# A change to a kernel

A Trainium2 kernel in raw Bass. Each change is traced through the code before it is run; then its result is given, and at the end why.

## The inputs

From the reference program:

~~~python
D_MODEL = 1024
BATCH = 1
SEQ = 512
DEPTH = 1
HEAD_DIM = 64
A_Q_HEADS = 8
A_KV_HEADS = 2
A_WINDOW = 128
B_GROUPS = ((128, 1), (512, 4), (2048, 16))
B_HEADS_PER_GROUP = 8
A_WIDTH = A_Q_HEADS * HEAD_DIM
B_WIDTH = B_HEADS_PER_GROUP * HEAD_DIM
N_BRANCHES = 2
N_BUCKETS = 32
MAX_DISTANCE = 1024
REL_HEADS = A_Q_HEADS + len(B_GROUPS) * B_HEADS_PER_GROUP
PROJ_SIZES = (A_WIDTH, A_KV_HEADS * HEAD_DIM, A_KV_HEADS * HEAD_DIM,
              len(B_GROUPS) * B_WIDTH, len(B_GROUPS) * B_WIDTH, len(B_GROUPS) * B_WIDTH,
              A_WIDTH, B_WIDTH, N_BRANCHES * D_MODEL)
IN_WIDTH = sum(PROJ_SIZES)
EPS = 1e-6
NEG_INF = -1e30
DEPTH_2 = 2
D_MIX = D_MODEL
A_HEADS = 4
A_WIDTH_2 = A_HEADS * HEAD_DIM
A_CHUNK = 128
B_HEADS = 8
B_DK = 64
B_DV = 64
B_WIDTH_2 = B_HEADS * B_DV
B_CONV = 4
B_CHUNK = 64
C_HEADS = 4
C_DK = 32
C_DV = 64
C_KEY = C_HEADS * C_DK
C_WIDTH = C_HEADS * C_DV
C_RANK = 16
C_TAU = 16.0
C_CHUNK = 64
D_FF = 2816
EPS_2 = 1e-5
def setup_inputs(seed=0):
    out = dict(first_inputs(seed))
    for name, value in second_inputs(seed + 1).items():
        if name != "x":
            out[name + "_2"] = value
    return out
def setup_inputs(seed=0):
    import zlib
    import numpy as np
    out = dict(_drawn_inputs(seed))
    spreads = {}
    factors = {'norm_gain': 8.0,
     'q_norm_a': 8.0,
     'k_norm_a': 8.0,
     'q_norm_b': 8.0,
     'k_norm_b': 8.0,
     'sink_a': 8.0,
     'b_merge': 8.0,
     'sgu_ln_g_2': 8.0,
     'sgu_ln_b_2': 58.326,
     'sgu_b_2': 3.52,
     'gdn_norm_g_2': 2.719,
     'gla_gate_up_2': 3.661,
     'gla_gate_b_2': 8.0,
     'gla_norm_g_2': 5.053}
    for name, (base, spread) in spreads.items():
        noise = np.random.default_rng([zlib.crc32(name.encode()), seed]).standard_normal(out[name].shape)
        drawn = base * np.exp(spread * noise) if base else spread * noise
        out[name] = jnp.asarray(drawn.astype(out[name].dtype))
    for name, factor in factors.items():
        out[name] = (out[name] * factor).astype(out[name].dtype)
    return out
~~~

## The kernel

This version passes the check below. Parts that the changes do not touch are left out, as marked.

~~~python
from contextlib import ExitStack
import numpy as np
import concourse.bass as bass
from concourse import mybir
F32 = mybir.dt.float32
F32R = mybir.dt.float32r
ALU = mybir.AluOpType
ACT = mybir.ActivationFunctionType
AXX = mybir.AxisListType.X
P = 128
TOK = 512
D = 1024
KT = D // P
DFF = 2816
FT = DFF // P
LAYERS = 2
ALPHA = (2.0 * LAYERS) ** 0.25
# ... lines 18 to 22 left out
UP = 2 * FT // 2
DOWN = 2 * KT
INP = 14
OUTP = KT // 2
PER = 2 * UP + 2 * DOWN + INP + OUTP
OFF_UP1, OFF_DN1 = 0, UP
OFF_IN = UP + DOWN
OFF_OUT = OFF_IN + INP
# ... lines 31 to 36 stand in the diff
ORDER = (0, 2, 1, 3)
VW = (128, 256, 256, 256)
PROJ = 22
GATE0 = PROJ
# ... lines 41 to 64 left out
def slots():
    steps = [(6, 7), (8, 9), (10, 11)] + [(12 + 3 * i, 13 + 3 * i, 14 + 3 * i) for i in range(13)]
    share, last = {}, {0: -5, 1: -5, 2: -4, 3: -3, 4: -2, 5: -1}
    for n, tiles in enumerate(steps):
# ... lines 69 to 100 left out
def const_columns():
    at, parts = {}, []
# ... lines 103 to 136 left out
PK_LN, PK_CONV, PK_GN, PK_LAN, PK_ALOG, PK_DT, PK_GB, PK_UP = 0, 48, 96, 97, 98, 99, 100, 104
# ... lines 138 to 142 left out
SIGNALS = {
    "mean_matrix_set": "1 / D is written",
    "apart_pe": "nobody waits for these three: such an increment stands between a wait and",
    "apart_dve": "an instruction that is to carry no wait of its own",
    "apart_pool": "(the same, on GpSimd)",
    "columns_set": "VectorE has set the constant columns",
    "consts_in": "constants",
    "bias_consts_in": "constants of the bias rows",
    "x_in": "the input",
    "rel_in": "relative position table",
    "first_params_in": "first block's parameters",
    "layer_params_in": "a layer's parameters",
    "spatial_params_in": "a layer's spatial gating parameters",
    "stored": "the output is in DRAM",
# ... lines 157 to 173 stand in the diff
    "conv_first": "first tap (ScalarE)",
    "conv_tap": "a further tap (VectorE)",
    "conv_silu": "silu of two tiles",
    "head_square": "squares of a tile",
    "head_ms": "each head's mean square",
    "head_std": "root",
    "head_rstd": "reciprocal",
    "head_normed": "normed tile",
    "gla_logits": "gate logits",
    "gla_pe": "TensorE: scores, keys by token, state increments, outputs",
    "gla_gate_act": "ScalarE: steps of the gates",
# ... lines 185 to 269 left out
def program(nc, stream, pk, sg, consts, bias_consts, rel, p1, x_in, out):
    with ExitStack() as ctx:
# ... lines 272 to 275 left out
        def sb(name, kb, shape, dt=F32):
            return nc.alloc_sbuf_tensor_at(name, shape, dt, offset=OFS + int(kb * K1))
# ... lines 278 to 282 left out
        xh = sb("xh", 64, [P, KT, TOK], F32R)
        xl = sb("xl", 80, [P, KT, TOK], F32R)
        hh = sb("hh", 96, [P, FT, TOK], F32R)
        hl = sb("hl", 140, [P, FT, TOK], F32R)
        silu_t = sb("sg_t", 184, [P, 2, TOK])
# ... lines 288 to 296 stand in the diff
        qT, kT, vT = qkv[:, 0:4, :], qkv[:, 4:8, :], qkv[:, 8:12, :]
        kN = sb("kN", 120, [P, PAIRS, NCH, CH])
        vN = sb("vN", 128, [P, PAIRS, NCH, CH])
# ... lines 300 to 328 left out
        oA = sb("oA", 128, [P, 2, TOK])
        stat = sb("stat", 132, [P, 4, 6])
        mv = sb("mv", 132.125, [P, 4, 2])
# ... lines 332 to 342 stand in the diff
        vg = sb("vg", 112, [P, 4, TOK])
        bias_wide = sb("btw", 120, [P, 8, 384])
        group_out = sb("og", 132, [P, 4, 4, TOK])
# ... lines 346 to 368 left out
        def C(name):
            a, w = CONST_AT[name]
            return const[:, a:a + w]
        sel = C("sel").rearrange("p (a b) -> p a b", a=PAIRS)
        seln = C("seln").rearrange("p (a b) -> p a b", a=2)
        def bc(v, n=NCH):
            return v.unsqueeze(1).to_broadcast([P, n, v.shape[1]])
        def col(v):
            return v.unsqueeze(2).to_broadcast([P, v.shape[1], CH])
        def chunks(v):
            return v.rearrange("p (c t) -> p c t", t=CH)
# ... lines 380 to 387 stand in the diff
        def n_evac(l, p, off):
            n = (min(off, OFF_DN1) + (max(off - OFF_IN, 0) if off <= OFF_DN2 else OFF_DN2 - OFF_IN)) // 2
            if p:
                n += max(min(off, OFF_IN) - OFF_DN1, 0) // 2 + max(off - OFF_DN2, 0) // 2
            return l * (E0_PER + p * 2 * KT) + BASE_E + n
        def c_no(l, off):
            return l * PER + BASE + off
        def eps_col(name):
            k = ("eps_ln", "eps2", "eps_l2").index(name)
            return cols[:, k:k + 1]
        IN_ROWS, IN_CQK, IN_CV, IN_AU, IN_AV, IN_CR, IN_Z = range(6, 13)
        def in_products_pe(l, pe, chunk_t, chunk_n, ready):
            te = nc.tensor
            for j in range(INP):
                pe.wait_ge(evac[j % 2], n_evac(l, j % 2, OFF_IN) + j // 2)
# ... lines 403 to 408 left out
                if j == IN_CQK:
                    pe.wait_ge(evac[0], n_evac(l, 0, OFF_IN) + IN_ROWS // 2 + 1)
                    te.matmul(ps[:, 4, :], params[64:80, PK_UP:PK_UP + P], rows[64:80, :], start=True, stop=True).then_inc(s["gla_logits"], 1)
# ... lines 412 to 420 left out
        def in_products_act(l, act, round_chunk):
# ... lines 422 to 424 left out
            for j in range(INP):
                p = j % 2
                n = c_no(l, OFF_IN) + j
                act.wait_ge(s["chunk_used"], n + 1)
                if j in into:
# ... lines 430 to 434 left out
                    ac.activation(dst[:, :, :], src, fn).then_inc(evac[p], 1)
                if j < 6:
                    for k in range(2):
                        t = 2 * j + k
                        ac.activation(qkv[:, t, :], ps[:, 2 * p + k, :], ACT.Copy, scale=params[:, PK_CONV + 4 * t + 3:PK_CONV + 4 * t + 4]).then_inc(s["conv_first"], 1)
# ... lines 440 to 456 left out
                if j == IN_CR:
                    act.wait_ge(s["spatial_dve"], l * 16 + 8)
                    ac.activation(sgt[:, :], mv[:, :, 1], ACT.Sqrt, bias=eps_col("eps2")).then_inc(s["spatial_std"], 1)
        def gates_act(l, act):
            ac = nc.scalar
            act.wait_ge(s["gla_logits"], l + 1)
            ac.activation(la[:, :], ps[:, 4, :], ACT.Abs, bias=params[:, PK_GB:PK_GB + 1]).then_inc(s["gla_gate_act"], 1)
            act.wait_ge(evac[0], n_evac(l, 0, OFF_IN) + IN_ROWS // 2 + 1)
# ... lines 465 to 560 left out
        def norm_squares(act, tiles, n0, first=False, t0=0):
# ... lines 562 to 565 left out
        def norm_roots(act, tiles, n0, scale, eps, first=False, t0=0):
# ... lines 567 to 577 left out
        def heads_norm_pe(pe, n_tiles, n0, first=False):
# ... lines 579 to 584 left out
        def heads_norm_dve(dve, tiles, factors, n0, then=None, first=False):
# ... lines 586 to 787 left out
        def mixer_pool(l, pool):
            gp = nc.gpsimd
# ... lines 790 to 816 left out
        def mixer_dve(l, dve):
# ... lines 818 to 891 left out
            def by_token(v):
                return v[:, :, :].rearrange("p c a -> p a c").unsqueeze(3).to_broadcast([P, PAIRS, NCH, CH])
# ... lines 894 to 912 left out
            for c in range(NCH):
# ... lines 914 to 916 left out
                ve.tensor_tensor(unew[:, :, :], u_own[:, :, c, :], ps[:, 0, 0:256].rearrange("p (a t) -> p a t", t=CH), ALU.add).then_inc(s["rec_unew"], 1)
# ... lines 918 to 924 left out
                ve.tensor_tensor(state[:, (c + 1) % 2], tmp[:, 0, 0:256].rearrange("p (a t) -> p a t", t=CH), ps[:, 3, 0:256].rearrange("p (a t) -> p a t", t=CH),
                                 ALU.add).then_inc(s["rec_state"], 1)
# ... lines 927 to 932 left out
        def own(v, r):
# ... lines 934 to 950 left out
        def rest(pool, n, p):
            pool.wait_ge(s["chunk_hi"], n + 1)
            pool.wait_ge(s["chunk_lo"], n)
            nc.gpsimd.tensor_tensor(wl[:, p, :], raw[:, p, :], wh[:, p, :].bitcast(F32), ALU.subtract).then_inc(s["chunk_lo"], 1)
        def block1_pool(pool):
            gp = nc.gpsimd
            pool.dma_start(rel_table[0:32, :], rel).then_inc(s["rel_in"], 16)
            pool.dma_start(params1[:, :], p1).then_inc(s["first_params_in"], 16)
            for k in range(KT):
                pool.wait_ge(s["h_tile_hi"], k + 1)
                gp.tensor_tensor(xl[:, k, :], h_new[:, k % 4, :], xh[:, k, :].bitcast(F32), ALU.subtract).then_inc(s["h_tile_lo"], 1)
# ... lines 962 to 976 left out
            for pr in range(PAIRS):
                pool.wait_ge(s["y_weighted"], 4 * pr + 4)
                gp.tensor_tensor(group_out[:, 1, pr, :], group_out[:, 1, pr, :], group_out[:, 2, pr, :], ALU.add).then_inc(s["y_sum"], 1)
                pool.wait_ge(s["y_sum"], 2 * pr + 1)
                gp.tensor_tensor(group_out[:, 1, pr, :], group_out[:, 1, pr, :], group_out[:, 3, pr, :], ALU.add).then_inc(s["y_sum"], 1)
                for b in range(2):
                    k = 2 * pr + b
                    pool.wait_ge(s["y_hi"], k + 1)
                    gp.tensor_tensor(yl[:, 4 * b + pr, :], group_out[:, b, pr, :], yh[:, 4 * b + pr, :].bitcast(F32), ALU.subtract).then_inc(s["y_lo"], 1)
            for f in range(4):
                pool.wait_ge(s["merge_hi"], f + 1)
# ... lines 988 to 994 stand in the diff
            def first_chunk(p):
                act.wait_ge(landed[p], 16)
                ac.activation(wh[:, p, :], raw[:, p, :], ACT.Copy).then_inc(s["chunk_hi"], 1)
            act.wait_ge(s["x_in"], 16)
            for k in range(KT):
                if k >= 4:
                    act.wait_ge(s["ms_x"], k - 3)
                ac.activation(bsq[:, X_SLOT[k % 4], :], x[:, k, :], ACT.Square).then_inc(s["sq_x"], 1)
# ... lines 1003 to 1005 left out
            ac.activation(bsq[:, 2, :], ps[:, 5, :], ACT.Sqrt, bias=eps_col("eps_l2")).then_inc(s["rms_x"], 1)
            first_chunk(1)
            for k in range(KT):
                act.wait_ge(s["h_tile"], k + 1)
                ac.activation(xh[:, k, :], h_new[:, k % 4, :], ACT.Copy).then_inc(s["h_tile_hi"], 1)
            def copy_out(j):
                c, t = divmod(j, 2)
                kind, a = tile_kind(j)
                act.wait_ge(s["chunk_used"] if t else s["tile_done"], c + 1)
                src = ps[:, j % 2, :]
                if kind == "v":
                    w, col = VW[ORDER[a // 4]], v_col(a)
                    ac.activation(vg[:, 2 * t:2 * t + 2, col:col + w], src[:, 0:2 * w].rearrange("p (a b) -> p a b", a=2), ACT.Copy).then_inc(s["tile_copied"], 1)
                elif kind == "z":
                    if a == 6:
                        act.wait_ge(s["qk_normed"], len(QK))
                    ac.activation(gate_tile(a), src, ACT.Copy).then_inc(s["tile_copied"], 1)
                else:
# ... lines 1024 to 1026 left out
                    if kind == "q":
                        ac.activation(back(bsq[:, m % 2, :]), tiled(src, r), ACT.Square).then_inc(s["qk_square"], 1)
                        ac.activation(back(qg[:, q_slot(a), :]), tiled(src, r), ACT.Copy).then_inc(s["tile_copied"], 1)
                    else:
                        ac.activation(own(bsq[:, m % 2, :], r), view(src, r), ACT.Square).then_inc(s["qk_square"], 1)
                        ac.activation(own(kg[:, k_slot(a), :], r), view(src, r), ACT.Copy).then_inc(s["tile_copied"], 1)
            def roots(i):
                for m in (2 * i, 2 * i + 1):
# ... lines 1035 to 1037 left out
                    ac.activation(bsq[:, 2 + m % 2, :], ps[:, 2 + m % 2, :], ACT.Sqrt, bias=eps_col("eps_l2")).then_inc(s["qk_std"], 1)
# ... lines 1039 to 1060 left out
            for g in range(4):
                act.wait_ge(s["stat_ps"], g + 1)
                ac.activation(tiled(stat_rows[0:8, g, :], VIEW[g]), back(ps[0:8, 2 + g, :]), ACT.Copy).then_inc(s["stat_max"], 1)
# ... lines 1064 to 1070 left out
            ac.activation(shared[0:8, 0, :], shared[0:8, 0, :], ACT.Exp, bias=params1[0:8, P1_SINK:P1_SINK + 1]).then_inc(s["stat_exp"], 1)
# ... lines 1072 to 1106 left out
        def block1_dve(dve, rest_chunk):
# ... lines 1108 to 1128 left out
            def normed(m):
                kind, a = tile_kind(QK[m])
                first = a < 4
# ... lines 1132 to 1237 left out
        def block1_pe(pe):
# ... lines 1239 to 1253 left out
            def features(n, kk, rh, rl, dst, w0, width, block):
                p = n % 2
                steps = [(w, r, k) for k in range(kk) for w, r in ((wh, rh), (wh, rl), (wl, rh))]
# ... lines 1257 to 1267 left out
                            mm.then_inc(s["chunk_used"] if t else s["tile_done"], 1)
# ... lines 1269 to 1291 left out
                                        mm.then_inc(s["chunk_used"] if t else s["tile_done"], 1)
# ... lines 1293 to 1299 left out
                                    mm.then_inc(s["chunk_used"] if t else s["tile_done"], 1)
# ... lines 1301 to 1371 left out
            def h_tile(n, t):
                mm = features(n, KT, lambda k: xh[:, k, :], lambda k: xl[:, k, :], ps[:, 2 * (n % 2) + t, :], t * P, P, 256)
                if t:
                    mm.then_inc(s["chunk_used"], 1)
# ... lines 1376 to 1395 left out
            for f in range(4):
# ... lines 1397 to 1411 left out
                mm.then_inc(s["chunk_used"], 1)
                n += 3
            for j in range(4):
# ... lines 1415 to 1426 left out
                mm.then_inc(s["chunk_used"], 1)
                n += 1
        @block.sync
        def _(sp):
            sp.dma_start(x[:, :, :], x_in).then_inc(s["x_in"], 16)
            sp.dma_start(raw[:, 0, :], stream[0]).then_inc(landed[0], 16)
            sp.dma_start(const[:, :], consts).then_inc(s["consts_in"], 16)
            sp.dma_start(raw[:, 1, :], stream[1]).then_inc(landed[1], 16)
            sp.dma_start(bias_cst[:, :], bias_consts).then_inc(s["bias_consts_in"], 16)
            with sp.Fori(1, N_CHUNKS // 2) as i:
                for p in range(2):
# ... lines 1438 to 1446 stand in the diff
            gp = nc.gpsimd
            def hidden_rest(l, w, i):
                n = l * 22 + w * 11 + i + 1
# ... lines 1450 to 1482 stand in the diff
            ac = nc.scalar
            def round_chunk(n, p):
                act.wait_ge(landed[p], (n - p) * 8 + 16)
                act.wait_ge(s["chunk_used"], n - 1)
                ac.activation(wh[:, p, :], raw[:, p, :], ACT.Copy).then_inc(s["chunk_hi"], 1)
            def up(l, w, i, off):
                n = c_no(l, off) + i * 2
                act.wait_ge(s["chunk_used"], n + 1)
                act.wait_ge(evac[1], n_evac(l, 1, off) + i)
                ac.activation(silu_t[:, :, :], ps[:, 0:2, :], ACT.Silu).then_inc(evac[0], 1)
                round_chunk(n + 2, 0)
# ... lines 1494 to 1537 stand in the diff
            def rest_chunk(n, p):
                dve.wait_ge(s["chunk_hi"], n + 1)
                ve.tensor_tensor(wl[:, p, :], raw[:, p, :], wh[:, p, :].bitcast(F32), ALU.subtract).then_inc(s["chunk_lo"], 1)
            def up(l, w, i, off):
                n = c_no(l, off) + i * 2
                rest_chunk(n + 2, 0)
                dve.wait_ge(s["chunk_used"], n + 2)
                dve.wait_ge(evac[0], n_evac(l, 0, off) + i + 1)
# ... lines 1546 to 1579 stand in the diff
            dve.memset(cols[:, 2:3], EPS_L2).then_inc(s["columns_set"], 1)
            dve.memset(exp_a[:, :], 0.0).then_inc(s["columns_set"], 1)
            dve.wait_ge(s["columns_set"], 4)
            dve.sem_inc(s["level_t"], 8)
            block1_dve(dve, rest_chunk)
            with dve.Fori(0, LAYERS) as l:
                dve.wait_ge(s["chunk_lo"], c_no(l, OFF_UP1) + 2)
                dve.sem_inc(s["apart_dve"], 1)
                with dve.Fori(0, UP // 2) as i:
# ... lines 1589 to 1610 stand in the diff
                with dve.Fori(0, UP // 2) as i:
# ... lines 1612 to 1619 stand in the diff
            te = nc.tensor
            def accumulate(dst, ks, wslice, rh, rl, start, stop):
                steps = []
                for k in ks:
                    steps += [(wh, rh, k), (wh, rl, k), (wl, rh, k)]
                for m, (w, r, k) in enumerate(steps):
                    mm = te.matmul(dst, wslice(w, k), r(k), start=(start and m == 0), stop=(stop and m == len(steps) - 1))
                return mm
            def chunk_t(l, off, i, p, cols=256, order=range(KT), ready=None):
                n = c_no(l, off) + i
                pe.wait_ge(s["chunk_lo"], n + 1)
                if ready:
# ... lines 1632 to 1637 left out
                    mm.then_inc(s["chunk_used"], 1)
# ... lines 1639 to 1643 left out
                mm.then_inc(s["chunk_used"], 1)
            def chunk_n(l, off, i, p):
                n = c_no(l, off) + i
                pe.wait_ge(s["chunk_lo"], n + 1)
                for t in range(4):
                    steps = [(xx, w, k) for k in range(KT) for xx, w in ((xh, wh), (xl, wh), (xh, wl))]
                    dst = ps[:, 2 * p + t // 2, 256 * (t % 2):256 * (t % 2) + 256]
                    for m, (a, w, k) in enumerate(steps):
                        mm = te.matmul(dst, a[:, k, t * P:(t + 1) * P], w[:, p, k * 256:(k + 1) * 256],
                                       start=(m == 0), stop=(m == len(steps) - 1))
                mm.then_inc(s["chunk_used"], 1)
            def up(l, w, i, off, ready=None):
                for p in range(2):
# ... lines 1657 to 1680 stand in the diff
            with pe.Fori(0, LAYERS) as l:
                up(l, 0, 0, OFF_UP1, normed(l, 0))
                with pe.Fori(1, UP // 2) as i:
                    up(l, 0, i, OFF_UP1)
# ... lines 1685 to 1700 stand in the diff
                    up(l, 1, i, OFF_UP2)
# ... lines 1702 to 1709 stand in the diff
    return w.reshape(k // P, P, n // cols, cols).transpose(2, 1, 0, 3).reshape(n // cols, P, k // P * cols)
def pad(c):
    out = np.zeros(c.shape[:2] + (2048,), c.dtype)
    out[:, :, :c.shape[2]] = c
# ... lines 1714 to 1719 left out
def layer_chunks(a, l):
# ... lines 1721 to 1725 left out
    order = [blocks(w[:, c:c + 256], 256) for c in (512, 768, 1024, 1280, 1536, 1792)]
# ... lines 1727 to 1775 left out
def lay_out(a):
    parts = first_chunks(a)
# ... lines 1778 to 1802 left out
~~~

## The check

Each version is built for the chip and then run in the instruction-level simulator with its race detector on. The run must end, and the outputs must be finite and agree with the reference within bounds. A version can fail by a data race, a semaphore race, a deadlock, NaN or inf, wrong values, a read of memory that it has not written, or a refusal by the build. The simulator fills memory that was never written with NaN and refuses most reads of bytes that still belong to an earlier tile.

## Change 1, to the kernel above

~~~diff
--- before.py
+++ after.py
@@ -31,6 +31,8 @@
 OFF_UP2 = OFF_OUT + OUTP
 OFF_DN2 = OFF_UP2 + UP
 K1 = 1024
+EARLY, LATE = (0, 1, 2, 3, 4, 6), (5, 7)
+X_ORDER = (0, 1, 2, 3, 5, 4, 7, 6)
 VIEW = (1, 1, 4, 4)
 HALF = (128, 64, 64, 64)
 WIDE = (True, True, False, False)
@@ -157,17 +159,26 @@
     "chunk_hi": "ScalarE has rounded a chunk to its hi part",
     "chunk_lo": "a chunk's lo part is written",
     "chunk_used": "TensorE is through with a chunk",
-    "x_parts_even": "an even tile of x and its parts are written",
-    "x_parts_odd": "an odd tile's",
+    "x_parts_early": "a tile of x's parts, of those VectorE subtracts",
+    "x_parts_late": "and of those GpSimd subtracts",
     "hidden_hi": "two hidden tiles' hi parts",
     "hidden_lo": "and their lo parts",
     "z_sum": "the running sum of z over tiles",
-    "ln_mean": "mean",
-    "ln_centred": "a centred tile",
-    "ln_square": "its square",
-    "ln_var": "added to the variance",
-    "ln_std": "root",
-    "ln_rstd": "reciprocal",
+    "ln_shift": "the mean of the first four tiles",
+    "ln_shifted": "a tile less that mean",
+    "ln_square": "a shifted tile's square",
+    "ln_square_sum": "added to the sum of squares",
+    "out_early": "the last but one tile of the mixer's product is in PSUM",
+    "out_early_x": "and added to x",
+    "ln_mean": "mean of the shifted tiles, over all partitions",
+    "ln_mean_sb": "and in SBUF",
+    "ln_columns": "mean and mean square by token",
+    "ln_column": "VectorE's steps on these columns",
+    "ln_std": "root by token",
+    "ln_diagonal": "1 / std on the diagonal",
+    "ln_rstd": "1 / std over all partitions",
+    "ln_centred": "a tile centred by VectorE",
+    "ln_centred_pool": "and by GpSimd",
     "ln_scaled": "a tile times gain / std",
     "ln_x": "ScalarE has written a tile of x",
     "ln_hi": "its hi part",
@@ -288,9 +299,10 @@
         hidden = sb("hf", 188, [P, 2, TOK])
         zacc = sb("zacc", 184, [P, TOK])
         zn = sb("zn", 96, [P, KT, TOK])
-        sq = sb("sq", 112, [P, 4, TOK])
-        rstd = sb("rstd", 192, [P, TOK])
-        std = sb("std", 194, [P, TOK])
+        sqacc = sb("sqa", 186, [P, TOK])
+        sqt = sb("sqt", 188, [P, 2, TOK])
+        diag = sb("diag", 192, [P, 4, P])
+        lncol = sb("lncol", 194, [P, 4, 4])
         const = sb("cst", 196, [P, NC])
         params = sb("pkt", 196 + NC * 4 / K1 + 0.03125, [P, NPK])
         qkv = sb("qkv", 96, [P, 12, TOK])
@@ -332,11 +344,13 @@
         sgt = sb("sgt", 132.25, [P, 4])
         gtA = sb("gtA", 132.5, [P, NCH])
         cols = sb("cols", 206.25, [P, 8])
+        exp_root = cols[:, 7:8]
         ps = nc.alloc_psum_tensor("ps", [P, 8, TOK], F32)
         Xb = qkv[:, 8:12, :].rearrange("p a (c t) -> p a c t", t=CH)
         oT = qkv[:, 8:12, :]
         bk = qkv[:, 4:8, :].rearrange("p a (c t) -> p a c t", t=CH)
         nwT, u_own = Tm, LT
+        shift_ps, mean_ps, col_ps, rstd_ps = (ps[:, b, :] for b in (4, 5, 6, 7))
         sgw = sgp[:, SG_W:SG_W + 512].rearrange("p (h i) -> p h i", i=P)
         qg = sb("qg", 96, [P, 4, TOK])
         kg = sb("kg", 104, [P, 4, TOK])
@@ -380,8 +394,13 @@
         landed = [sem("landed0"), sem("landed1")]
         evac = [sem("evac0"), sem("evac1")]
         s = {name: sem(name) for name in SIGNALS}
-        xr = [s["x_parts_even"], s["x_parts_odd"]]
+        xr = [s["x_parts_early"], s["x_parts_late"]]
         block = ctx.enter_context(nc.Block())
+        def parts(k):
+            return xr[k in LATE]
+        def parts_at(l, w, k):
+            own = LATE if k in LATE else EARLY
+            return (l * 3 + w) * len(own) + own.index(k) + 1
         BASE_E = (BASE - MERGE0) // 2
         E0_PER = (OFF_DN1 + OFF_DN2 - OFF_IN) // 2
         N_CHUNKS = BASE + LAYERS * PER + 2
@@ -988,7 +1007,7 @@
                 gp.tensor_tensor(merge_l[:, 2 * f:2 * f + 2, :], merge[:, 2, :, :], merge_h[:, 2 * f:2 * f + 2, :].bitcast(F32), ALU.subtract).then_inc(s["merge_lo"], 1)
             for k in range(KT):
                 pool.wait_ge(s["x1_hi"], k + 1)
-                gp.tensor_tensor(xl[:, k, :], x[:, k, :], xh[:, k, :].bitcast(F32), ALU.subtract).then_inc(xr[k % 2], 1)
+                gp.tensor_tensor(xl[:, k, :], x[:, k, :], xh[:, k, :].bitcast(F32), ALU.subtract).then_inc(parts(k), 1)
         X_SLOT = (0, 1, 3, 5)
         def block1_act(act, round_chunk):
             ac = nc.scalar
@@ -1438,9 +1457,9 @@
                     sp.wait_ge(s["chunk_lo"], i * 2 + p - 1)
                     sp.dma_start(raw[:, p, :], stream[bass.ds(i * 2 + p, 1)].rearrange("a p n -> (a p) n")).then_inc(landed[p], 16)
             for m in range(4):
-                k = 4 * (m % 2) + m // 2
-                sp.wait_ge(s["ln_x"], 24 * LAYERS - KT + 2 * m + 2)
-                sp.dma_start(out[:, k:k + 3:2, :], x[:, k:k + 3:2, :]).then_inc(s["stored"], 16)
+                k = 2 * m
+                sp.wait_ge(s["ln_x"], 24 * LAYERS - KT + max(X_ORDER.index(k), X_ORDER.index(k + 1)) + 1)
+                sp.dma_start(out[:, k:k + 2, :], x[:, k:k + 2, :]).then_inc(s["stored"], 16)
             sp.wait_ge(s["stored"], 4 * 16)
         @block.gpsimd
         def _(pool):
@@ -1450,33 +1469,39 @@
                 pool.wait_ge(s["hidden_hi"], n)
                 gp.tensor_tensor(hl[:, bass.ds(i * 2, 2), :], hidden[:, :, :], hh[:, bass.ds(i * 2, 2), :].bitcast(F32), ALU.subtract).then_inc(s["hidden_lo"], 1)
             def down_rests(l, off):
-                with pool.Fori(0, KT) as f:
+                with pool.Fori(0, KT - 1) as f:
                     for p in range(2):
                         rest(pool, c_no(l, off) + f * 2 + p + 2, p)
-            def norm_rest(l, w):
-                for k in range(0, KT, 2):
-                    pool.wait_ge(s["ln_hi"], l * 24 + w * 8 + k + 1)
-                    pool.wait_ge(s["ln_x"], l * 24 + w * 8 + k // 2 + 1)
-                    gp.tensor_tensor(xl[:, k, :], x[:, k, :], xh[:, k, :].bitcast(F32), ALU.subtract).then_inc(xr[0], 1)
+                rest(pool, c_no(l, off) + DOWN, 0)
+            def norm_pool(l, w, last):
+                n = l * 3 + w
+                pool.wait_ge(s["ln_mean_sb"], n + 1)
+                for k in range(2, 6):
+                    gp.tensor_tensor(x[:, k, :], x[:, k, :], sqt[:, 0, :], ALU.subtract).then_inc(s["ln_centred_pool"], 1)
+                rest(pool, last, 1)
+                for k in LATE:
+                    pool.wait_ge(s["ln_hi"], n * 8 + k + 1)
+                    pool.wait_ge(s["ln_x"], n * 8 + X_ORDER.index(k) + 1)
+                    gp.tensor_tensor(xl[:, k, :], x[:, k, :], xh[:, k, :].bitcast(F32), ALU.subtract).then_inc(parts(k), 1)
             block1_pool(pool)
             pool.sem_inc(s["hidden_lo"], 1)
             with pool.Fori(0, LAYERS) as l:
-                for r in range(2):
-                    pool.wait_ge(xr[r], l * 12 + 4)
+                for k in (EARLY[-1], LATE[-1]):
+                    pool.wait_ge(parts(k), parts_at(l, 0, k))
                 pool.dma_start(params[:, :], pk[bass.ds(l, 1)].rearrange("a p n -> (a p) n")).then_inc(s["layer_params_in"], 16)
                 with pool.Fori(0, UP // 2) as i:
                     hidden_rest(l, 0, i)
                 down_rests(l, OFF_DN1)
-                norm_rest(l, 0)
+                norm_pool(l, 0, c_no(l, OFF_DN1) + DOWN + 1)
                 pool.dma_start(sgp[:, :], sg[bass.ds(l, 1)].rearrange("a p n -> (a p) n")).then_inc(s["spatial_params_in"], 16)
                 mixer_pool(l, pool)
-                for j in range(OUTP):
+                for j in range(OUTP - 1):
                     rest(pool, c_no(l, OFF_OUT) + j + 2, j % 2)
-                norm_rest(l, 1)
+                norm_pool(l, 1, c_no(l, OFF_OUT) + OUTP + 1)
                 with pool.Fori(0, UP // 2) as i:
                     hidden_rest(l, 1, i)
                 down_rests(l, OFF_DN2)
-                norm_rest(l, 2)
+                norm_pool(l, 2, c_no(l, OFF_DN2) + DOWN + 1)
                 pool.wait_ge(s["ln_x"], l * 24 + 24)
         @block.scalar
         def _(act):
@@ -1494,44 +1519,92 @@
                 act.wait_ge(evac[1], n_evac(l, 1, off) + i + 1)
                 ac.activation(hh[:, bass.ds(i * 2, 2), :], hidden[:, :, :], ACT.Copy).then_inc(s["hidden_hi"], 1)
                 round_chunk(n + 3, 1)
-            def norm(l, w):
-                for k in range(KT):
-                    act.wait_ge(s["ln_centred"], l * 24 + w * 8 + k + 1)
+            def squares(l, w, tiles, evicted=None):
+                for k in tiles:
+                    n = (l * 3 + w) * 6
+                    act.wait_ge(s["ln_shifted"], (l * 3 + w) * 8 + k + 1)
                     if k >= 4:
-                        act.wait_ge(s["ln_var"], l * 24 + w * 8 + k - 3)
-                    ac.activation(sq[:, k % 4, :], x[:, k, :], ACT.Square).then_inc(s["ln_square"], 1)
-                act.wait_ge(s["ln_var"], l * 24 + w * 8 + 8)
-                ac.activation(std[:, :], ps[:, 5, :], ACT.Sqrt, bias=eps_col("eps_ln")).then_inc(s["ln_std"], 1)
+                        evicted(k)
+                    if k >= 3:
+                        act.wait_ge(s["ln_square_sum"], n + k - 2)
+                    ac.activation(sqt[:, k % 2, :] if k else sqacc[:, :], x[:, k, :], ACT.Square).then_inc(s["ln_square"], 1)
+            def root_table(l):
+                ac.activation(exp_root[:, :], cols[:, 0:1], ACT.Sqrt)
+            def norm(l, w, last):
+                n = l * 3 + w
+                act.wait_ge(s["ln_mean"], n + 1)
+                ac.activation(sqt[:, 0, :], mean_ps, ACT.Copy).then_inc(s["ln_mean_sb"], 1)
+                act.wait_ge(s["ln_column"], n * 4 + 3)
+                ac.activation(lncol[:, 2, :], lncol[:, 1, :], ACT.Sqrt, bias=eps_col("eps_ln")).then_inc(s["ln_std"], 1)
+                round_chunk(last, 1)
                 c = PK_LN + 16 * w + 8
-                for k in range(KT):
-                    act.wait_ge(s["ln_scaled"], l * 24 + w * 8 + k + 1)
+                def part(k):
+                    act.wait_ge(s["ln_scaled"], n * 8 + k + 1)
                     ac.activation(xh[:, k, :], zn[:, k, :], ACT.Identity, bias=params[:, c + k:c + k + 1]).then_inc(s["ln_hi"], 1)
-                    if k % 2 == 0:
-                        ac.activation(x[:, k, :], zn[:, k, :], ACT.Identity, bias=params[:, c + k:c + k + 1]).then_inc(s["ln_x"], 1)
-                for k in range(1, KT, 2):
+                def whole(k):
                     ac.activation(x[:, k, :], zn[:, k, :], ACT.Identity, bias=params[:, c + k:c + k + 1]).then_inc(s["ln_x"], 1)
-                act.wait_ge(s["ln_x"], l * 24 + w * 8 + 8)
+                part(0)
+                part(1)
+                whole(0)
+                part(2)
+                whole(1)
+                part(3)
+                whole(2)
+                part(4)
+                whole(3)
+                part(5)
+                whole(5)
+                part(6)
+                whole(4)
+                part(7)
+                whole(7)
+                whole(6)
+                act.wait_ge(s["ln_x"], n * 8 + 8)
+            def down(l, w, off):
+                def evicted(k):
+                    act.wait_ge(evac[1], n_evac(l, 1, off) + k + 1)
+                with act.Fori(0, 5) as f:
+                    for p in range(2):
+                        round_chunk(c_no(l, off) + f * 2 + p + 2, p)
+                n = c_no(l, off) + 2
+                squares(l, w, (0, 1, 2, 3))
+                for f in (5, 6):
+                    squares(l, w, (f - 1,), evicted)
+                    round_chunk(n + 2 * f, 0)
+                    round_chunk(n + 2 * f + 1, 1)
+                squares(l, w, (6,), evicted)
+                round_chunk(n + 14, 0)
+                root_table(l)
+                squares(l, w, (7,), evicted)
+                norm(l, w, n + 15)
             act.wait_ge(s["consts_in"], 16)
             block1_act(act, round_chunk)
             with act.Fori(0, LAYERS) as l:
                 act.wait_ge(s["layer_params_in"], l * 16 + 16)
                 with act.Fori(0, UP // 2) as i:
                     up(l, 0, i, OFF_UP1)
-                with act.Fori(0, KT) as f:
-                    for p in range(2):
-                        round_chunk(c_no(l, OFF_DN1) + f * 2 + p + 2, p)
-                norm(l, 0)
+                down(l, 0, OFF_DN1)
                 in_products_act(l, act, round_chunk)
                 mixer_act(l, act)
-                for j in range(OUTP):
-                    round_chunk(c_no(l, OFF_OUT) + j + 2, j % 2)
-                norm(l, 1)
+                def evicted(k):
+                    if k < 6:
+                        act.wait_ge(evac[0], n_evac(l, 0, OFF_OUT) + 2)
+                    elif k == 6:
+                        act.wait_ge(s["out_early_x"], l + 1)
+                    else:
+                        act.wait_ge(evac[1], n_evac(l, 1, OFF_OUT) + 2)
+                n = c_no(l, OFF_OUT) + 2
+                round_chunk(n, 0)
+                round_chunk(n + 1, 1)
+                squares(l, 1, (0, 1, 2, 3))
+                round_chunk(n + 2, 0)
+                squares(l, 1, (4, 5, 6), evicted)
+                root_table(l)
+                squares(l, 1, (7,), evicted)
+                norm(l, 1, n + 3)
                 with act.Fori(0, UP // 2) as i:
                     up(l, 1, i, OFF_UP2)
-                with act.Fori(0, KT) as f:
-                    for p in range(2):
-                        round_chunk(c_no(l, OFF_DN2) + f * 2 + p + 2, p)
-                norm(l, 2)
+                down(l, 2, OFF_DN2)
         @block.vector
         def _(dve):
             ve = nc.vector
@@ -1546,34 +1619,90 @@
                 dve.wait_ge(s["hidden_lo"], l * 22 + w * 11 + i + 1)
                 ve.tensor_tensor(hidden[:, :, :], ps[:, 2:4, :], silu_t[:, :, :], ALU.mult).then_inc(evac[1], 1)
                 rest_chunk(n + 3, 1)
-            def down(l, w, i, off):
-                for q in range(2):
-                    f = i * 2 + q
-                    n = c_no(l, off) + i * 4 + q * 2
-                    dve.wait_ge(s["chunk_used"], n + 2)
-                    xf = x[:, bass.ds(f, 1), :].rearrange("p a t -> p (a t)")
-                    ve.scalar_tensor_tensor(out=xf, in0=ps[:, 2 * q, :], scalar=0.5 / ALPHA, in1=xf, op0=ALU.mult, op1=ALU.add).then_inc(evac[1], 1)
-                    dve.wait_ge(evac[1], n_evac(l, 1, off) + f + 1)
-                    dve.wait_ge(s["z_sum"], l * 27 + w * 9 + f + 1)
-                    ve.tensor_tensor(zacc[:, :], zacc[:, :], xf, ALU.add).then_inc(s["z_sum"], 1)
+            def add_sum(l, w, k, m):
+                dve.wait_ge(s["z_sum"], l * 27 + w * 9 + m)
+                ve.tensor_tensor(zacc[:, :], zacc[:, :], x[:, k, :], ALU.add).then_inc(s["z_sum"], 1)
+            def shift(l, w):
+                n = l * 3 + w
+                dve.wait_ge(s["ln_shift"], n + 1)
+                for k in range(KT):
+                    ve.scalar_tensor_tensor(out=x[:, k, :], in0=shift_ps, scalar=-2.0, in1=x[:, k, :], op0=ALU.mult, op1=ALU.add).then_inc(s["ln_shifted"], 1)
+                dve.wait_ge(s["z_sum"], l * 27 + w * 9 + 5)
+                ve.scalar_tensor_tensor(out=zacc[:, :], in0=shift_ps, scalar=-8.0, in1=zacc[:, :], op0=ALU.mult, op1=ALU.add).then_inc(s["z_sum"], 1)
+            def add_squares(l, w, tiles):
+                n = l * 3 + w
+                for k in tiles:
+                    dve.wait_ge(s["ln_square"], n * 8 + k + 1)
+                    if k > 1:
+                        dve.wait_ge(s["ln_square_sum"], n * 6 + k - 1)
+                    ve.tensor_tensor(sqacc[:, :], sqacc[:, :], sqt[:, k % 2, :], ALU.add).then_inc(s["ln_square_sum"], 1)
+            def down(l, w, off):
+                with dve.Fori(0, 2) as i:
+                    for q in range(2):
+                        f = i * 2 + q
+                        dve.wait_ge(s["chunk_used"], c_no(l, off) + i * 4 + q * 2 + 2)
+                        xf = x[:, bass.ds(f, 1), :].rearrange("p a t -> p (a t)")
+                        ve.scalar_tensor_tensor(out=xf, in0=ps[:, 2 * q, :], scalar=0.5 / ALPHA, in1=xf, op0=ALU.mult, op1=ALU.add).then_inc(evac[1], 1)
+                        dve.wait_ge(evac[1], n_evac(l, 1, off) + f + 1)
+                        dve.wait_ge(s["z_sum"], l * 27 + w * 9 + f + 1)
+                        ve.tensor_tensor(zacc[:, :], zacc[:, :], xf, ALU.add).then_inc(s["z_sum"], 1)
+                shift(l, w)
+                for f in range(4, KT):
+                    dve.wait_ge(s["chunk_used"], c_no(l, off) + f * 2 + 2)
+                    dve.wait_ge(s["ln_shifted"], (l * 3 + w) * 8 + f + 1)
+                    ve.scalar_tensor_tensor(out=x[:, f, :], in0=ps[:, f % 2 * 2, :], scalar=0.5 / ALPHA, in1=x[:, f, :], op0=ALU.mult, op1=ALU.add).then_inc(evac[1], 1)
+                    if f < 7:
+                        dve.wait_ge(evac[1], n_evac(l, 1, off) + f + 1)
+                        add_sum(l, w, f, f + 2)
+                        add_squares(l, w, ((1, 2, 3, 4), (5,), (6,))[f - 4])
+                dve.wait_ge(evac[1], n_evac(l, 1, off) + KT)
             def norm(l, w):
-                dve.wait_ge(s["ln_mean"], l * 3 + w + 1)
-                for k in range(KT):
-                    ve.tensor_tensor(x[:, k, :], x[:, k, :], ps[:, 4, :], ALU.subtract).then_inc(s["ln_centred"], 1)
-                dve.wait_ge(s["ln_std"], l * 3 + w + 1)
-                ve.reciprocal(rstd[:, :], std[:, :]).then_inc(s["ln_rstd"], 1)
-                dve.wait_ge(s["ln_rstd"], l * 3 + w + 1)
-                for k in range(KT + 3):
-                    if k < KT:
-                        c = PK_LN + 16 * w + k
-                        ve.scalar_tensor_tensor(out=zn[:, k, :], in0=x[:, k, :], scalar=params[:, c:c + 1], in1=rstd[:, :], op0=ALU.mult, op1=ALU.mult).then_inc(s["ln_scaled"], 1)
-                    j = k - 2
-                    if j > 0 and j % 2:
-                        dve.wait_ge(s["ln_hi"], l * 24 + w * 8 + j + 1)
-                        dve.wait_ge(s["ln_scaled"], l * 24 + w * 8 + j + 1)
-                        c = PK_LN + 16 * w + 8 + j
-                        ve.scalar_tensor_tensor(out=xl[:, j, :], in0=zn[:, j, :], scalar=params[:, c:c + 1], in1=xh[:, j, :].bitcast(F32),
-                                                op0=ALU.add, op1=ALU.subtract).then_inc(xr[1], 1)
+                n = l * 3 + w
+                def centre(k):
+                    ve.tensor_tensor(x[:, k, :], x[:, k, :], mean_ps, ALU.subtract).then_inc(s["ln_centred"], 1)
+                dve.wait_ge(s["ln_mean"], n + 1)
+                centre(0)
+                dve.wait_ge(s["ln_columns"], n + 1)
+                ve.tensor_copy(lncol[:, 0, :], col_ps[:, 0:4]).then_inc(s["ln_column"], 1)
+                dve.wait_ge(s["ln_column"], n * 4 + 1)
+                ve.tensor_tensor(lncol[:, 1, :], lncol[:, 0, :], lncol[:, 0, :], ALU.mult).then_inc(s["ln_column"], 1)
+                dve.wait_ge(s["ln_column"], n * 4 + 2)
+                ve.tensor_tensor(lncol[:, 1, :], col_ps[:, 4:8], lncol[:, 1, :], ALU.subtract).then_inc(s["ln_column"], 1)
+                dve.wait_ge(s["ln_std"], n + 1)
+                ve.reciprocal(lncol[:, 3, :], lncol[:, 2, :]).then_inc(s["ln_column"], 1)
+                dve.wait_ge(s["ln_column"], n * 4 + 4)
+                ve.scalar_tensor_tensor(out=diag[:, :, :], in0=C("ident").unsqueeze(1).to_broadcast([P, 4, P]), scalar=float(D),
+                                        in1=lncol[:, 3, :].unsqueeze(2).to_broadcast([P, 4, P]), op0=ALU.mult, op1=ALU.mult).then_inc(s["ln_diagonal"], 1)
+                for k in (1, 6, 7):
+                    centre(k)
+                def scaled(k):
+                    if 2 <= k < 6:
+                        dve.wait_ge(s["ln_centred_pool"], n * 4 + k - 1)
+                    else:
+                        dve.wait_ge(s["ln_centred"], n * 4 + (0, 1, 6, 7).index(k) + 1)
+                    c = PK_LN + 16 * w + k
+                    ve.scalar_tensor_tensor(out=zn[:, k, :], in0=x[:, k, :], scalar=params[:, c:c + 1], in1=rstd_ps, op0=ALU.mult, op1=ALU.mult).then_inc(s["ln_scaled"], 1)
+                def low(k):
+                    dve.wait_ge(s["ln_hi"], n * 8 + k + 1)
+                    dve.wait_ge(s["ln_scaled"], n * 8 + k + 1)
+                    c = PK_LN + 16 * w + 8 + k
+                    ve.scalar_tensor_tensor(out=xl[:, k, :], in0=zn[:, k, :], scalar=params[:, c:c + 1], in1=xh[:, k, :].bitcast(F32),
+                                            op0=ALU.add, op1=ALU.subtract).then_inc(parts(k), 1)
+                dve.wait_ge(s["ln_rstd"], n + 1)
+                scaled(0)
+                scaled(1)
+                low(0)
+                scaled(2)
+                low(1)
+                scaled(3)
+                low(2)
+                scaled(4)
+                low(3)
+                scaled(5)
+                low(4)
+                scaled(6)
+                scaled(7)
+                low(6)
             dve.memset(mean_matrix[:, :], 1.0 / D).then_inc(s["mean_matrix_set"], 1)
             dve.memset(cols[:, 0:1], EPS2 / ALPHA ** 2).then_inc(s["columns_set"], 1)
             dve.memset(cols[:, 1:2], EPS2).then_inc(s["columns_set"], 1)
@@ -1589,22 +1718,36 @@
                     up(l, 0, i, OFF_UP1)
                 dve.wait_ge(evac[1], n_evac(l, 1, OFF_DN1))
                 ve.memset(zacc[:, :], 0.0).then_inc(s["z_sum"], 1)
-                with dve.Fori(0, KT // 2) as i:
-                    down(l, 0, i, OFF_DN1)
+                down(l, 0, OFF_DN1)
                 norm(l, 0)
                 in_products_dve(l, dve, rest_chunk)
                 mixer_dve(l, dve)
                 dve.wait_ge(s["delta_done"], l * 4 + 4)
                 ve.memset(zacc[:, :], 0.0).then_inc(s["z_sum"], 1)
-                for j in range(OUTP):
-                    n = c_no(l, OFF_OUT) + j
+                def add_products(j):
                     p = j % 2
-                    dve.wait_ge(s["chunk_used"], n + 1)
+                    dve.wait_ge(s["chunk_used"], c_no(l, OFF_OUT) + j + 1)
+                    if j == 2:
+                        dve.wait_ge(s["ln_shifted"], l * 24 + 8 + 6)
                     ve.scalar_tensor_tensor(out=x[:, 2 * j:2 * j + 2, :], in0=ps[:, 2 * p:2 * p + 2, :], scalar=1.0 / ALPHA, in1=x[:, 2 * j:2 * j + 2, :], op0=ALU.mult, op1=ALU.add).then_inc(evac[p], 1)
                     dve.wait_ge(evac[p], n_evac(l, p, OFF_OUT) + j // 2 + 1)
                     for k in range(2):
-                        dve.wait_ge(s["z_sum"], l * 27 + 9 + 2 * j + k + 1)
-                        ve.tensor_tensor(zacc[:, :], zacc[:, :], x[:, 2 * j + k, :], ALU.add).then_inc(s["z_sum"], 1)
+                        add_sum(l, 1, 2 * j + k, 2 * j + k + (1 if j < 2 else 2))
+                add_products(0)
+                add_products(1)
+                shift(l, 1)
+                add_products(2)
+                add_squares(l, 1, (1, 2, 3))
+                for k, ready in ((6, (s["out_early"], l + 1)), (7, (s["chunk_used"], c_no(l, OFF_OUT) + OUTP))):
+                    dve.wait_ge(*ready)
+                    dve.wait_ge(s["ln_shifted"], l * 24 + 8 + k + 1)
+                    ve.scalar_tensor_tensor(out=x[:, k, :], in0=ps[:, k - 4, :], scalar=1.0 / ALPHA, in1=x[:, k, :], op0=ALU.mult, op1=ALU.add).then_inc(
+                        evac[1] if k == 7 else s["out_early_x"], 1)
+                    if k == 6:
+                        dve.wait_ge(s["out_early_x"], l + 1)
+                        add_sum(l, 1, 6, 8)
+                        add_squares(l, 1, (4, 5, 6))
+                dve.wait_ge(evac[1], n_evac(l, 1, OFF_OUT) + 2)
                 norm(l, 1)
                 dve.wait_ge(s["chunk_lo"], c_no(l, OFF_UP2) + 2)
                 dve.sem_inc(s["apart_dve"], 1)
@@ -1612,8 +1755,7 @@
                     up(l, 1, i, OFF_UP2)
                 dve.wait_ge(evac[1], n_evac(l, 1, OFF_DN2))
                 ve.memset(zacc[:, :], 0.0).then_inc(s["z_sum"], 1)
-                with dve.Fori(0, KT // 2) as i:
-                    down(l, 2, i, OFF_DN2)
+                down(l, 2, OFF_DN2)
                 norm(l, 2)
         @block.tensor
         def _(pe):
@@ -1657,24 +1799,51 @@
                     pe.wait_ge(evac[p], n_evac(l, p, off) + i)
                     chunk_t(l, off, i * 2 + p, p, ready=None if p else ready)
             def normed(l, w):
-                return lambda k: pe.wait_ge(xr[k % 2], l * 12 + w * 4 + k // 2 + 1)
-            def down(l, w, i, off):
-                for q in range(2):
-                    pe.wait_ge(evac[1], n_evac(l, 1, off) + i * 2 + q - 1)
-                    for p in range(2):
-                        n = c_no(l, off) + i * 4 + q * 2 + p
-                        pe.wait_ge(s["chunk_lo"], n + 1)
-                        if p and q == 0:
-                            pe.wait_ge(s["hidden_lo"], l * 22 + w * 11 + 12)
-                        mm = accumulate(ps[:, 2 * q, :], range(11), lambda w_, k: w_[:, p, k * P:(k + 1) * P],
-                                        lambda k: hh[:, 11 * p + k, :], lambda k: hl[:, 11 * p + k, :], p == 0, p == 1)
-                        mm.then_inc(s["chunk_used"], 1)
+                return lambda k: pe.wait_ge(parts(k), parts_at(l, w, k))
+            def down_half(l, w, f, q, p, off):
+                n = c_no(l, off) + f * 2 + p
+                pe.wait_ge(s["chunk_lo"], n + 1)
+                mm = accumulate(ps[:, 2 * q, :], range(11), lambda w_, k: w_[:, p, k * P:(k + 1) * P],
+                                lambda k: hh[:, 11 * p + k, :], lambda k: hl[:, 11 * p + k, :], p == 0, p == 1)
+                mm.then_inc(s["chunk_used"], 1)
+            def down(l, w, off):
+                with pe.Fori(0, 2) as i:
+                    for q in range(2):
+                        pe.wait_ge(evac[1], n_evac(l, 1, off) + i * 2 + q - 1)
+                        down_half(l, w, i * 2 + q, q, 0, off)
+                        if q == 0:
+                            pe.wait_ge(s["hidden_lo"], l * 22 + w // 2 * 11 + 12)
+                        down_half(l, w, i * 2 + q, q, 1, off)
+                for f in range(4, KT):
+                    pe.wait_ge(evac[1], n_evac(l, 1, off) + f - 1)
+                    down_half(l, w, f, f % 2, 0, off)
+                    if f == 4:
+                        shift(l, w)
+                    if f == 7:
+                        sums(l, w)
+                    down_half(l, w, f, f % 2, 1, off)
+                pe.wait_ge(evac[1], n_evac(l, 1, off) + KT)
+            def shift(l, w):
+                pe.wait_ge(s["z_sum"], l * 27 + w * 9 + 5)
+                te.matmul(shift_ps, C("feat_mean"), zacc[:, :], start=True, stop=True).then_inc(s["ln_shift"], 1)
+            def by_token(m, v, first, last):
+                for t in range(4):
+                    mm = te.matmul(col_ps[:, 4 * m + t:4 * m + t + 1], v[:, t * P:(t + 1) * P], C("feat_mean")[:, 0:1], start=first and m == 0 and t == 0, stop=last and m == 1 and t == 3)
+                return mm
+            def sums(l, w):
+                pe.wait_ge(s["z_sum"], l * 27 + w * 9 + 9)
+                te.matmul(mean_ps, C("feat_mean"), zacc[:, :], start=True, stop=False)
+                by_token(0, zacc, True, False)
+                pe.wait_ge(s["ln_square_sum"], (l * 3 + w) * 6 + 6)
+                by_token(1, sqacc, False, False)
             def norm(l, w):
-                pe.wait_ge(s["z_sum"], l * 27 + w * 9 + 9)
-                te.matmul(ps[:, 4, :], C("feat_mean"), zacc[:, :], start=True, stop=True).then_inc(s["ln_mean"], 1)
-                for k in range(KT):
-                    pe.wait_ge(s["ln_square"], l * 24 + w * 8 + k + 1)
-                    te.matmul(ps[:, 5, :], C("feat_mean"), sq[:, k % 4, :], start=(k == 0), stop=(k == KT - 1)).then_inc(s["ln_var"], 1)
+                n = l * 3 + w
+                te.matmul(mean_ps, C("feat_mean"), x[:, 7, :], start=False, stop=True).then_inc(s["ln_mean"], 1)
+                by_token(0, x[:, 7, :], False, False)
+                pe.wait_ge(s["ln_square"], n * 8 + 8)
+                by_token(1, sqt[:, 1, :], False, True).then_inc(s["ln_columns"], 1)
+                pe.wait_ge(s["ln_diagonal"], n + 1)
+                te.matmul(rstd_ps, C("feat_mean"), diag[:, :, :].rearrange("p a t -> p (a t)"), start=True, stop=True).then_inc(s["ln_rstd"], 1)
             pe.sem_inc(s["level_x"], 4)
             pe.sem_inc(s["level_tx"], 4)
             block1_pe(pe)
@@ -1685,16 +1854,32 @@
                 pe.wait_ge(s["hidden_lo"], l * 22 + 7)
                 pe.wait_ge(evac[0], n_evac(l, 0, OFF_DN1))
                 pe.sem_inc(s["apart_pe"], 1)
-                with pe.Fori(0, KT // 2) as i:
-                    down(l, 0, i, OFF_DN1)
+                down(l, 0, OFF_DN1)
                 norm(l, 0)
                 in_products_pe(l, pe, chunk_t, chunk_n, normed(l, 1))
                 mixer_pe(l, pe)
-                for j in range(OUTP):
+                order = (0, 1, 6, 7, 2, 3, 4, 5)
+                for j in range(2):
                     pe.wait_ge(evac[j % 2], n_evac(l, j % 2, OFF_OUT) + j // 2)
-                    order = (0, 1, 6, 7, 2, 3, 4, 5)
                     chunk_t(l, OFF_OUT, j, j % 2, order=order,
                             ready=None if j else lambda k: pe.wait_ge(s["mixed_lo"], l * 8 + order.index(k) + 1))
+                def out_tile(j, t, ks):
+                    p = j % 2
+                    return accumulate(ps[:, 2 * p + t, :], ks, lambda w, k: w[:, p, k * 256 + t * P:k * 256 + (t + 1) * P],
+                                      lambda k: xh[:, k, :], lambda k: xl[:, k, :], ks[0] == 0, ks[-1] == KT - 1)
+                for j in (2, 3):
+                    pe.wait_ge(evac[j % 2], n_evac(l, j % 2, OFF_OUT) + j // 2)
+                    pe.wait_ge(s["chunk_lo"], c_no(l, OFF_OUT) + j + 1)
+                    mm = out_tile(j, 0, range(KT))
+                    if j == 2:
+                        shift(l, 1)
+                        out_tile(j, 1, range(KT)).then_inc(s["chunk_used"], 1)
+                    else:
+                        mm.then_inc(s["out_early"], 1)
+                        out_tile(j, 1, range(5))
+                        sums(l, 1)
+                        out_tile(j, 1, range(5, KT)).then_inc(s["chunk_used"], 1)
+                pe.wait_ge(evac[1], n_evac(l, 1, OFF_OUT) + 2)
                 norm(l, 1)
                 up(l, 1, 0, OFF_UP2, normed(l, 2))
                 with pe.Fori(1, UP // 2) as i:
@@ -1702,8 +1887,7 @@
                 pe.wait_ge(s["hidden_lo"], l * 22 + 11 + 7)
                 pe.wait_ge(evac[0], n_evac(l, 0, OFF_DN2))
                 pe.sem_inc(s["apart_pe"], 1)
-                with pe.Fori(0, KT // 2) as i:
-                    down(l, 1, i, OFF_DN2)
+                down(l, 2, OFF_DN2)
                 norm(l, 2)
 def blocks(w, cols):
     k, n = w.shape
~~~

### Trace

1. Hunks in order.
 - Constants: EARLY, LATE, X_ORDER.
 - SIGNALS: parts split 6/2, new ln_* and out_early* names.
 - SBUF: `sq`, `rstd`, `std` go; `sqacc` 186, `sqt` 188, `diag` 192, `lncol` 194 come in.
 - `exp_root` is `cols[:, 7:8]`; PSUM names for banks 4 to 7.
 - `parts`/`parts_at`, then block 1's increments.
 - SP: stores pairs of neighbouring tiles.
 - GpSimd: `norm_pool` centres tiles 2 to 5, writes lo parts 5 and 7 and takes the last chunk's rest.
 - ScalarE: `squares`, `down`, a new `norm`.
 - VectorE: `shift`, `add_squares`, `down`, `norm`, out products.
 - TensorE: `shift`, `sums`, `by_token`, a diagonal matmul, out products in halves.

2. Arithmetic of the shift. After four tiles zacc holds their sum. Taking `feat_mean` as 1/D, as its earlier use for the mean implies, shift_ps = sum/1024, half the mean over 512 features. `scalar=-2.0` subtracts that mean from each tile; `scalar=-8.0` removes four tiles' worth from zacc. Tiles 4 to 7 are shifted before their product is added, so their sums are shifted as well. The mean, E[x²] − mean² and the centring all use shifted values. Consistent.

3. z_sum, nine per norm: memset 1, tiles 0 to 3 reach 5, the shift 6, then tiles 4, 5, 6 wait 6, 7, 8 (`f + 2`) and reach 9. In the out products j=0,1 wait 1 to 4, j=2 waits 6 and 7, k=6 waits 8. `sums` waits 9. Tile 7 enters through `te.matmul(mean_ps, ..., x[:, 7, :], start=False, stop=True)`. Agrees.

4. Squares: ln_square 8 per norm, ln_square_sum 6. Square 3 overwrites sqt[1] after sum count 1 (tile 1); square 6 overwrites sqt[0] after count 4; square 7 overwrites sqt[1] after count 5, tile 5. Tile 0 goes to sqacc, and VectorE's first add waits for ln_square 2. The mean copy into sqt[0] follows ln_mean, behind PE's wait for count 6. Slots are safe.

5. Does `down` deadlock? ScalarE rounds chunks 2 to 11, the last needing chunk_used 10, that is chunk 9. PE's shift lies between chunks 8 and 9 and needs only four tiles' adds. Square 3 waits for sum 1, which VectorE does after chunk_used 10; chunks 8 and 9 are already rounded. Square 4 waits for evac[1] 5, which VectorE gives before its sums. Then chunks 12, 13, square 5, chunks 14, 15, square 6. PE's `sums` at f=7 needs count 6, hence square 6, hence evac 7 (chunk 13). ScalarE then rounds chunk 16 after chunk 14 is used, before `sums`. Square 7 waits for evac 8. No cycle. GpSimd covers 2 to 15 in seven trips, then 16, then 17 in `norm_pool`.

6. Out products: ScalarE rounds 2 and 3, squares 0 to 3, rounds 4, squares 4, 5, 6. Square 3 needs sum 1, after chunk_used 3; chunk 2 needs no square. Square 4 needs sum 2 and evac[0] 2, square 6 needs sum 4 and out_early_x. VectorE adds tile 6 and zacc, then sums 4, 5, 6. PE splits tile 7 at k=5: start on the first part, stop on the second, in bank 3, with `sums` in banks 5 and 6 between. No cycle; evac counts stay two per parity.

7. PSUM groups. `by_token` starts only at m=0, t=0; the Trainium skill's PSUM page says this clears the bits of the whole bank, so columns 1 to 7 overwrite on first touch and accumulate afterwards. Column 0 has just been written. Columns 0 to 3 become the mean and 4 to 7 the mean square, the latter with tile 7 from sqt[1]. The mean group lies in bank 5 alone. Correct.

8. Diagonal: token t·128+p sits at lncol[p, t]. `diag` = ident · 1024 · rstd, and a 1/D matmul spreads it over all partitions in bank 7. ln_column counts 1 to 4; ScalarE's root waits 3, VectorE's reciprocal waits ln_std. Every VectorE instruction has at most one tensor in PSUM; GpSimd reads the mean from SBUF. Legal.

9. Is bank 5 read by two engines? ScalarE's `ac.activation(sqt[:, 0, :], mean_ps, ACT.Copy)` and VectorE's `centre(0)` both follow ln_mean with nothing between them. The Trainium skill's PSUM page counts read against read on one bank and quadrant as a collision on the chip. Neither access writes, so no bytes are raced for; whether the simulator's detector marks this pair is not shown. This stays a risk.

10. Overlays. sqacc lies in the second half of silu_t, sqt on hidden. The first writes follow ln_shifted, behind PE's `hidden_lo ... + 12`, with `w // 2 * 11` giving 0 and 11. Hidden is rewritten after ln_centred_pool and ln_rstd, which cover GpSimd's and PE's reads. zn over hh is written after ln_rstd, when all of down's matmuls are through. diag and lncol stay inside the old rstd and std. exp_root has one writer and no reader; who else uses column 7 is in lines left out.

11. x tiles. GpSimd centres 2 to 5 after ln_mean_sb, behind z_sum 9 and count 6, so the adds and squares have finished. `centre(7)` follows ln_columns, hence PE's and ScalarE's reads of tile 7. `scaled` waits on ln_centred with order (0, 1, 6, 7) or on the pool's count. All covered.

12. Parts. EARLY has six increments per norm in order 0, 1, 2, 3, 4, 6; LATE has two. Block 1 fills `parts_at(0, 0, k)` = 6 and 2; norm (l, w) fills index w+1, and (0, 2) matches (1, 0). ScalarE's `whole` order is 0, 1, 2, 3, 5, 4, 7, 6, exactly X_ORDER, so GpSimd's and SP's ln_x counts hold. The sums 24·LAYERS − 8 + 2, 4, 6, 8 cover the pairs.

13. Could `chunk_lo` be incremented for in-chunk 2 before GpSimd's late chunk 1? Chunk 2's rounding needs chunk 0 used, and PE's chunk 0 needs LATE parts, which GpSimd increments after `rest(last, 1)` and after further waits. Ordered. params is reloaded only after ln_x 24 and the next parts counts.

14. No certain fault follows from the steps. The riskiest new access is the shared read of bank 5 in step 9: two reads, which leave values intact unless the checker models the collision. Next is ScalarE's write of the mean into sqt[0], closed by `pe.wait_ge(s["ln_square_sum"], (l * 3 + w) * 6 + 6)` ahead of ln_mean. The forecast is a pass, with a bank conflict as the main alternative.

Verdict before the run: it passes the check (chance of passing: 77 in 100).

### Result

The version failed with a data race.

~~~text
PsumBankConflict: PSUM bank conflict (core 0): Activation READ(ps) and the earlier DVE READ(ps) both use PSUM bank 5, partitions 0-31, and nothing orders them: the earlier instruction is DVE instruction #632 and engine Activation is only synchronized with DVE instructions through #631.
Prior Instruction I-4170 : DVE TensorTensor wait:S[ln_mean]>=R[DVE_tmp_4063] out=[dt.float32@x_52_set:[[4096, 128], [1, 512]]] in=[dt.float32@x_52_set:[[4096, 128], [1, 512]], dt.float32@ps_set+2560:[[4096, 128], [1, 512]]] op=AluOpType.subtract  update:S[ln_centred]++1
Current Instruction I-1914 : ACT Activation wait:S[ln_mean]>=R[Activation_tmp_1911] out=[dt.float32@sqt_62_set:[[1024, 128], [1, 512]]] in=[dt.float32@ps_set+2560:[[4096, 128], [1, 512]], 0, 1, 0] func=ActivationFunctionType.Copy  update:S[ln_mean_sb]++1
~~~

## Trying a fix

Step 9 found this fault. The Activation READ, I-1914, is the copy of `mean_ps` into `sqt`; the DVE READ, #632 or I-4170, is `centre(0)`. Both wait only for `ln_mean` on bank 5. VectorE must also wait for `ln_mean_sb`, which orders every `centre` read after the copy.

~~~diff
--- before.py
+++ after.py
@@ -1662,4 +1662,5 @@
                     ve.tensor_tensor(x[:, k, :], x[:, k, :], mean_ps, ALU.subtract).then_inc(s["ln_centred"], 1)
                 dve.wait_ge(s["ln_mean"], n + 1)
+                dve.wait_ge(s["ln_mean_sb"], n + 1)
                 centre(0)
                 dve.wait_ge(s["ln_columns"], n + 1)
~~~

The copy increments `ln_mean_sb` once per norm, so `n + 1` fits all three norms and VectorE reads bank 5 only afterwards. ScalarE reaches the copy without needing anything from VectorE beyond work already finished before `norm`, so no cycle arises. No space changes. The first message may hide a later fault, most likely in the left-out mixer's use of banks 4 to 7 or the overlaid buffers. Chance of passing: 80 in 100.

The patched version passed the check.

The patched version passed, so the added wait closes the reported pair and no second fault showed in the simulator; it was not run on a chip. The patch cures the fault: `centre(0)` and the later `centre` reads now follow ScalarE's copy out of bank 5. It gives up the overlap of that copy with `centre(0)`, and leaves the wait for `ln_mean` ahead of it redundant. No other printed place needs mending for this pair.

## Why change 1 failed

The deciding rule is in the PSUM page of the Trainium skill and in the message: two engines on one bank and quadrant collide, reads against reads included. The kernel before the change was safe because only VectorE read the mean, in bank 4, and ScalarE's root read bank 5.

A chip would be harmed if the reads overlap, which a shared release makes likely (not run): `PSUM_COLLISION`, status 1004, and mostly wrong data.

The trace in hindsight. Step 9 found the exact pair and quoted the rule, then set it aside: "Neither access writes, so no bytes are raced for; whether the simulator's detector marks this pair is not shown." The check's list names a data race but no bank conflict; the result reports the conflict as a data race, and the page counts read with read. Step 9 had itself noted "nothing between them", so the hazard on the chip was certain from the printed code, though whether the check reports it was not. Step 14 then ranked it as a mere risk and said that two reads "leave values intact unless the checker models the collision". That is false by the same page, which says colliding readers mostly get wrong data.

Step 8 tested legality one instruction at a time, one PSUM input each, so it could not see this. The recount of `z_sum`, squares, chunk rests and parts in steps 3 to 5 and 12 holds, and the patched version's pass agrees with it.

To carry over. When a change gives a PSUM bank and quadrant a second reader on another engine, check that a semaphore orders the two reads, because ScalarE and VectorE reading one bank and quadrant at the same time collide even though neither writes.
